# A change to a kernel

A Trainium2 kernel in raw Bass. Each change is traced through the code before it is run; then its result is given, and at the end why.

## The inputs

From the reference program:

~~~python
D_MODEL = 2048
BATCH = 1
SEQ = 256
DEPTH = 2
GRID_W = 64
CTX_LEN = 256
D_MLSTM = D_MODEL // 2
N_MLSTM_HEADS = 4
MLSTM_HEAD_DIM = D_MLSTM // N_MLSTM_HEADS
MLSTM_CHUNK = 64
QK_CONV = 3
N_DIR = 2
D_POOL = D_MODEL - D_MLSTM
POOL_WINDOWS = (2, 4, 8, 16)
N_POOL_GROUPS = len(POOL_WINDOWS)
POOL_GROUP_DIM = D_POOL // N_POOL_GROUPS
N_GATE = 2 * N_DIR * N_MLSTM_HEADS
N_IN_EVEN = 5 * D_MLSTM + N_GATE + 2 * D_POOL
EVEN_SPLITS = (D_MLSTM, 2 * D_MLSTM, 3 * D_MLSTM, 4 * D_MLSTM, 5 * D_MLSTM,
               5 * D_MLSTM + N_GATE, 5 * D_MLSTM + N_GATE + D_POOL)
D_SGU = D_MODEL
N_SGU_HEADS = 8
SGU_HEAD_DIM = D_SGU // N_SGU_HEADS
SGU_CHUNK = 128
N_IN_ODD = 3 * D_SGU
N_EVEN = (DEPTH + 1) // 2
N_ODD = DEPTH // 2
DEEPNORM_ALPHA = (2.0 * DEPTH) ** 0.25
DEEPNORM_BETA = (8.0 * DEPTH) ** -0.25
LN_EPS = 1e-5
DEPTH_2 = 1
PLE_DIM = 256
RMS_EPS = 1e-6
N_HEADS = 16
QK_NOPE_DIM = 128
QK_ROPE_DIM = 64
V_HEAD_DIM = 128
QK_HEAD_DIM = QK_NOPE_DIM + QK_ROPE_DIM
def setup_inputs(seed=0):
    out = dict(first_inputs(seed))
    for name, value in second_inputs(seed + 1).items():
        if name != "x":
            out[name + "_2"] = value
    return out
def setup_inputs(seed=0):
    import zlib
    import numpy as np
    out = dict(_drawn_inputs(seed))
    spreads = {}
    factors = {'ctx': 2.855,
     'conv_qk': 2.719,
     'b_igate': 64.0,
     'mh_norm_g': 5.963,
     'pool_scale': 4.221,
     'sgu_ln_g': 4.774,
     'sgu_ln_b': 7.933,
     'b_sp': 3.501,
     'b_gate_2': 8.0,
     'q_norm_2': 4.816,
     'kv_norm_2': 3.941,
     'b_rg_a_2': 64.0,
     'b_rg_x_2': 64.0,
     'ple_norm_2': 26.025,
     'conv_b_2': 5.63,
     'ffn_norm_2': 2.923}
    for name, (base, spread) in spreads.items():
        noise = np.random.default_rng([zlib.crc32(name.encode()), seed]).standard_normal(out[name].shape)
        drawn = base * np.exp(spread * noise) if base else spread * noise
        out[name] = __import__('jax').numpy.asarray(drawn.astype(out[name].dtype))
    for name, factor in factors.items():
        out[name] = (out[name] * factor).astype(out[name].dtype)
    return out
~~~

## The kernel

This version passes the check below. Parts that the changes do not touch are left out, as marked.

~~~python
from contextlib import ExitStack
import numpy as np
import concourse.bass as bass
from concourse import mybir
F32 = mybir.dt.float32
F32R = mybir.dt.float32r
U32 = mybir.dt.uint32
F16 = mybir.dt.float16
ALU = mybir.AluOpType
ACT = mybir.ActivationFunctionType
AX = mybir.AxisListType.X
P = 128
T = 256
D = 2048
KC = D // P
# ... lines 16 to 19 left out
TILES = 4
# ... lines 21 to 37 left out
VEC = [("ada_b", 96), ("pln_g", 32), ("pln_b", 32), ("conv_q", 24), ("conv_k", 24), ("mh_g", 8), ("pool_s", 8),
# ... lines 39 to 55 left out
STAGES = [
    ("first", "N" * 36, 1, 0, "D"),
# ... lines 58 to 66 left out
    ("out0", "NNP" * 6 + "NPNPNN", 1, 1, "D"),
    ("v1", "NNPNNPNNPNNP" * 2, 1, 1, "D"),
# ... lines 69 to 92 left out
K0 = {"o": 4, "zm": 8, "up": 12, "out0": 8, "z1": 8}
# ... lines 94 to 100 left out
def plan():
    u = n = p = td = ta = t = 0
    out = {}
    for name, pattern, iters, tiles, eng in STAGES:
        s = Stage()
        s.name, s.pattern, s.iters, s.tiles, s.eng = name, pattern, iters, tiles, eng
        s.u0, s.n0, s.p0, s.t0, s.td, s.ta = u, n, p, t, td, ta
# ... lines 108 to 122 left out
PLAN, N_UNITS, N_SPLIT = plan()
# ... lines 124 to 130 left out
TURNS = {"v1": BY_GROUP, "cc": BY_GROUP, "wo": LAST_GROUP, "pq": LAST_GROUP}
LO_DVE = {"v1": (1,), "cc": (1,)}
# ... lines 133 to 138 left out
def program(nc, A, out):
    with ExitStack() as ctx:
# ... lines 141 to 154 left out
        mod = fixed("mod", [P, 96, 2], F32)
# ... lines 156 to 168 left out
        bank = [ctx.enter_context(nc.psum_tensor(f"bank{i}", [P, 512], F32)) for i in range(8)]
        sems = {}
        def S(name):
            if name not in sems:
                sems[name] = ctx.enter_context(nc.semaphore(name))
            return sems[name]
        slot_loaded = [S(f"slot_loaded{i}") for i in range(RING)]
        hi_done, lo_done, half_done = S("hi_done"), S("lo_done"), S("half_done")
        plain_done = S("plain_done")
        tile_free = {"D": S("tile_free_dve"), "A": S("tile_free_act")}
        def V(name, i=0, n=1):
            return vec[:, VOFF[name] + i:VOFF[name] + i + n]
        def C(name, a=0, b=None):
            w = dict(CON)[name]
            return con[:, COFF[name] + a:COFF[name] + (w if b is None else b)]
# ... lines 184 to 190 left out
        xl = [zone("xl_hi", 0, [P, KC, T], F32R), zone("xl_lo", 16, [P, KC, T], F32R)]
# ... lines 192 to 225 left out
        accs = {"out0": acc3, "v1": acc4, "z1": acc5}
# ... lines 227 to 292 left out
        SPLITS = {
            "out0": (xl, y0, "y0_hi", 0, "y0_ready", 2),
            "v1": (xl, tx, "xm1_hi", 0, "xm1", 0), "out1": (yh, uu, "y1_hi", 0, "y1_ready", 2),
            "cc": (xl, rt, "n2_hi", 0, "n2", 0), "ro": (ry, yr, "ry_hi", 0, "ry_ready", 0),
# ... lines 297 to 300 left out
        def _(sp):
# ... lines 302 to 310 left out
            for s in ORDER:
                L = len(s.pattern)
                def load(u, pos, it, first):
                    uu_ = s.u0 + pos
                    if first:
# ... lines 316 to 335 left out
        def iterations(eng, s, body, mid=None, peel=0):
            if s.iters > 1:
                cuts = sorted({0, peel, s.iters - 1} | (set() if mid is None else {mid[0]}))
                for a, b in zip(cuts, cuts[1:]):
                    if mid is not None and a == mid[0]:
                        mid[1]()
                    if b - a == 1:
                        body(a, False)
                        continue
                    with eng.Fori(a, b) as it:
                        body(it, False)
            body(s.iters - 1, True)
        @block.gpsimd
        def _(pool):
# ... lines 350 to 358 left out
            for s in ORDER[1:]:
                if s.npi:
# ... lines 361 to 365 left out
                    def body(it, last):
# ... lines 367 to 381 left out
                    body(0, False)
                    if iters > 1:
                        with pool.Fori(1, iters) as it:
                            body(it, False)
# ... lines 386 to 388 left out
        def _(pe):
# ... lines 390 to 396 left out
            def two_units(s, mv):
                for j, g in TURNS[s.name]:
                    n, f = s.n0 + j, g // 2
                    b = (2 * n + f) % NBUF
                    if g % 2 == 0:
                        pe.wait_ge(lo_done, 2 * n + f + 1)
                    if j == 0:
                        moving_ready(s.name, g)
                    if g == 0:
                        pe.wait_ge(tile_free[s.eng], s.base + j + 1)
                    for k in range(GR * g, GR * (g + 1)):
                        for w, x in ((hb, 0), (hb, 1), (lb, 0)):
                            mm = pe.matmul(bank[(s.t0 + j) % TILES][:, 0:T], w[b][:, (k % 8) * P:(k % 8 + 1) * P],
                                           mv[x][:, k, :], start=(k == 0 and w is hb and x == 0),
                                           stop=(k == KC - 1 and w is lb))
                    if j == 0 and g % 2 == 1:
                        mm.then_inc(half_done, 1)
                    if j == 1 and g == NG - 1:
                        mm.then_inc(half_done, 2)
            def n_unit(s, movs, per_tile, it, j):
                n_tiles = s.tiles // len(movs)
                n = s.n0 + j + it * s.npi
                for f in range(2):
                    b = (2 * (s.n0 + j) + f) % NBUF
                    pe.wait_ge(lo_done, 2 * n + f + 1)
                    for i in range(8 * f, min(8 * f + 8, n_tiles * per_tile)):
                        t, k = i // per_tile, i % per_tile
                        if s.name == "pg" and j == 0 and k == 3 * GR:
                            ple_sums(0, 3)
                        if s.name in SPLITS and isinstance(it, int) and it == 0 and j == 0 and k % GR == 0:
                            moving_ready(s.name, k // GR)
                        tile = [(j * n_tiles + t) * len(movs) + m for m in range(len(movs))]
                        if k == 0:
                            pe.wait_ge(tile_free[s.eng], s.base + tile[-1] + 1 + it * (s.npi * s.tiles))
                        for w, x in ((hb, 0), (hb, 1), (lb, 0)):
                            for m, mv in enumerate(movs):
                                mm = pe.matmul(bank[(s.t0 + tile[m]) % TILES][:, 0:T],
                                               w[b][:, (i % 8) * P:(i % 8 + 1) * P], mv[x][:, k, :],
# ... lines 435 to 445 stand in the diff
            def o_tokens():
                s = PLAN["o"]
                pe.wait_ge(tile_free["D"], TILES + s.td)
                for j in range(s.npi):
                    n = s.n0 + j
                    for f in range(2):
                        u = (2 * n + f) % NBUF
                        pe.wait_ge(lo_done, 2 * n + f + 1)
                        for q in range(2):
                            k = 4 * (j % 4) + 2 * f + q
                            for w_, x in ((hb, 0), (hb, 1), (lb, 0)):
                                for t in range(2):
                                    mm = pe.matmul(bank[(s.t0 + 2 * (j // 4) + t) % TILES][:],
                                                   xl[x][:, k, t * P:(t + 1) * P], w_[u][:, q * 512:(q + 1) * 512],
                                                   start=(k == 0 and w_ is hb and x == 0),
                                                   stop=(k == KC - 1 and w_ is lb))
                        mm.then_inc(half_done, 1)
            def run(name, movs=None, per_tile=KC, extra=None, mid=None, early=False):
                s = PLAN[name]
                if s.td and name not in ("wo", "pq"):
                    pe.wait_ge(tile_free["D"], TILES + s.td)
                if s.ta and not early:
                    pe.wait_ge(tile_free["A"], TILES + s.ta)
                def body(it, last):
                    j = 0
                    for pos, kind in enumerate(s.pattern):
                        if kind == "P":
                            continue
                        if name not in TURNS or j > 1:
                            n_unit(s, movs, per_tile, it, j)
                        elif j == 0:
                            two_units(s, movs[0])
                        if extra is not None:
                            extra(it, j)
                        j += 1
                iterations(pe, s, body, mid, 1 if name in SPLITS else 0)
# ... lines 482 to 502 left out
            def keep(n, b):
                for _ in range(n):
                    pe.matmul(bank[b][:, 0:T], ident, con[:, 0:T], start=True, stop=True, skip_group_check=True)
# ... lines 506 to 533 left out
            def both_sets(dst, w, b, i, mvs, k, first, last):
                for w_, x in ((w[0], 0), (w[0], 1), (w[1], 0)):
                    for m, mv in enumerate(mvs):
                        mm = pe.matmul(dst[:, m * T:(m + 1) * T], w_[b][:, (i % 8) * P:(i % 8 + 1) * P], mv[x][:, k, :],
                                       start=(first and w_ is w[0] and x == 0 and m == 0), stop=(last and w_ is w[1]),
# ... lines 539 to 542 left out
            for n, (kind, g, i) in enumerate(FIRST):
# ... lines 544 to 550 left out
                for f in range(2):
                    b = (2 * n + f) % NBUF
                    pe.wait_ge(lo_done, 2 * n + f + 1)
                    for i in range(8 * f, 8 * f + 8):
                        mm = both_sets(bank[i % 4], (hb, lb), b, i, (xl, xc), GR * g + i // 4,
# ... lines 556 to 558 left out
            for f in range(2):
                b = (2 * n + f) % NBUF
                pe.wait_ge(lo_done, 2 * n + f + 1)
                for i in range(8 * f, 8 * f + 8):
                    mm = both_sets(bank[7], (hb, lb), b, i, (xl, xc), i, i == 0, i == KC - 1)
# ... lines 564 to 577 left out
            run("v", [xl, xc], extra=lambda it, j: v_transposes(j + 1))
            ada_sum(0)
# ... lines 580 to 586 left out
            run("k", [xl, xc], extra=lambda it, j: v_transposes(j + 5) if j < 3 else None)
            ada_sum(1)
# ... lines 589 to 595 left out
            run("q", [xl])
            o_tokens()
            run("zm", [xl], early=True)
            run("up", [xl])
            ada_sum(2)
            run("zp", [xl])
# ... lines 602 to 631 left out
                pe.wait_ge(S("probs_ready"), i + 1)
                if i >= 2:
                    pe.wait_ge(S("h_half") if d == 0 else S("h_tok"), hd)
                for c in range(2):
                    tiles = ([0, 1, 2], [0, 1, 2, 3])[c] if d == 0 else ([0, 1, 3, 2], [0, 1, 3])[c]
                    for n, t in enumerate(tiles):
                        mm = pe.matmul(bank[2 * (i % 2) + c][:, 0:257], pt[i % 2][:, t, c * P:(c + 1) * P], vv[:, t, hd, :],
                                       start=(n == 0), stop=(n == len(tiles) - 1), skip_group_check=True)
                mm.then_inc(S("num_done"), 1)
            def turn_head(g):
                pe.wait_ge(S("head_norm"), g + 1)
                if g:
                    pe.wait_ge(S("head_y"), g)
                for c in range(2):
                    for t in range(2):
                        mm = pe.transpose(bank[4][:, c * T + t * P:c * T + (t + 1) * P], hk[:, g, t, c * P:(c + 1) * P],
                                          ident)
                mm.then_inc(S("h_turned"), 1)
            pe.wait_ge(S("qk_silu"), 2)
            pe.wait_ge(S("v_tok"), 8 + 1)
            pe.wait_ge(S("scan_in"), 2)
            pe.wait_ge(S("bc_kept"), NH)
            scores(0)
            pe.wait_ge(S("y0"), 2)
            prob_value(0)
            scores(1)
            prob_value(1)
            prob_value(2)
            scores(2)
            prob_value(3)
            prob_value(4)
            prob_value(5)
            scores(3)
            prob_value(6)
            turn_head(0)
# ... lines 667 to 677 stand in the diff
            feature_sum(sq1, bank[6][:, 0:T], "lnv_in", 1, "lnv_sum")
            run("u1", [xl])
            pe.wait_ge(S("v1_norm"), NG)
            for g in range(8):
                if g >= 2:
                    pe.wait_ge(S("v1_tok"), g - 1)
                for i in range(4):
                    j = 4 * g + i
                    mm = pe.transpose(bank[5 + g % 2][:, i * P:(i + 1) * P], vf[:, j % 16, (j // 16) * P:(j // 16 + 1) * P],
                                      ident)
                mm.then_inc(S("v1_tp"), 1)
            w = slot_wait("wsp")
            pe.wait_ge(S("v1_tok"), 8)
            for c in range(KC):
                b = bank[4 + c % 4]
                if c >= 4:
                    pe.wait_ge(S("sgu_read"), c - 3)
                for t in range(2):
                    mm = pe.matmul(b[:, t * P:(t + 1) * P], vt1[:, t, c * P:(c + 1) * P],
                                   w[:, (c // 2) * P:(c // 2 + 1) * P], start=True, stop=True, skip_group_check=True)
                mm.then_inc(S("sgu_done"), 1)
            run("z1", [xl])
            ada_sum(5)
            run("out1", [yh])
            acc_sum(bank[5][:, 0:T], 3, "ln1_sum")
            keep(5, 6)
            feature_sum(sq0, bank[6][:, 0:T], "ln1_in", 1, "ln1_sum")
            keep(20, 5)
            rot = con2[:, C2OFF["rot"]:C2OFF["rot"] + 128]
            def between_c(it, j):
                if j == 2:
                    feature_sum(rq, bank[7][:, 0:T], "rms_in", 1, "rms_sum")
                if j == 6:
                    feature_sum(csq[:, 0:4, :], bank[5][:, 0:T], "csq", 1, "c_sum")
# ... lines 712 to 714 left out
            run("cc", [xl], extra=between_c)
            keep(8, 6)
# ... lines 717 to 722 left out
            run("uk", [ckv], per_tile=4, extra=between_v)
# ... lines 724 to 740 left out
            run("uq", [cq], per_tile=6, extra=between_q)
# ... lines 742 to 789 left out
            run("xr", [xl], extra=lambda it, j: rnn_gates(j - 2) if j >= 2 else None)
            rnn_gates(KC - 2)
            rnn_gates(KC - 1)
            run("ga", [xl])
            run("yr", [xl])
            run("gr", [xl])
            run("ro", [ry])
            run("wo", [mt])
            run("pq", [ry], extra=lambda it, j: acc_sum(bank[7][:, 0:T], 4, "rms_sum") if j == 0 else None)
# ... lines 799 to 816 left out
            for r in range(2):
# ... lines 818 to 832 left out
                if r == 0:
                    with pe.Fori(0, 9) as it:
                        for j in range(4):
                            n_unit(s, [xl], KC, it, j)
                    gates_tp()
                    g = 0
                    for it in range(9, 16):
                        for j in range(4):
                            n_unit(s, [xl], KC, it, j)
# ... lines 842 to 844 left out
                else:
                    n_unit(s, [xl], KC, 0, 0)
                    pe.wait_ge(S("acc_used"), 2)
                    build(0, 0)
                    n_unit(s, [xl], KC, 0, 1)
                    n_unit(s, [xl], KC, 0, 2)
                    build(1, 1)
                    n_unit(s, [xl], KC, 0, 3)
                    with pe.Fori(1, 16) as it:
                        for j in range(4):
                            n_unit(s, [xl], KC, it, j)
# ... lines 856 to 858 left out
                last_bank = (PLAN[f"peer_u{r}"].t0 + I2 - 1) % TILES
# ... lines 860 to 862 left out
                def body(it, first, r=r, s=s, last_bank=last_bank):
                    for j in range(4):
                        n = s.n0 + j + it * 4
                        pe.wait_ge(S("wr_ready"), r * I2 + j + 1 + it * 4)
                        for f in range(2):
                            b = (2 * (s.n0 + j) + f) % NBUF
                            pe.wait_ge(lo_done, 2 * n + f + 1)
                            for c in range(8):
                                cc = 8 * f + c
                                if first and j == 0 and cc == 2 * last_bank:
                                    pe.wait_ge(tile_free["A"], TILES + s.ta)
                                o = bank[cc // 2][:, (cc % 2) * T:(cc % 2 + 1) * T]
                                for w_, x in ((hb, 0), (hb, 1), (lb, 0)):
                                    mm = pe.matmul(o, w_[b][:, c * P:(c + 1) * P], wr[j % 2][:, x, :],
                                                   start=(first and j == 0 and cc % 2 == 0 and w_ is hb and x == 0),
                                                   stop=False, skip_group_check=True)
                            mm.then_inc(half_done, 1)
                body(0, True)
                with pe.Fori(1, s.iters) as it:
                    body(it, False)
# ... lines 883 to 885 left out
            for j in range(2):
                for f in range(2):
# ... lines 888 to 891 left out
                    for t in range(4):
# ... lines 893 to 895 left out
                        for k in range(2):
                            for w, x in ((hb, 0), (hb, 1), (lb, 0)):
                                mm = pe.matmul(pp_tile(i),
                                               w[b][:, (2 * t + k) * P:(2 * t + k + 1) * P], pt_r[:, x, k, :],
                                               start=(k == 0 and w is hb and x == 0), stop=(k == 1 and w is lb),
# ... lines 901 to 907 left out
            run("pg", [xc], extra=pg_extra, early=True)
            acc_sum(bank[7][:, 0:T], 5, "rms_sum")
        @block.scalar
        def _(act):
# ... lines 912 to 918 left out
            def ahead(s, j, it, last):
# ... lines 920 to 924 left out
                elif not last:
                    u = s.u0 + s.npos[0]
                    hi(n, (u % RING, u // RING + 1 + (it + 1) * (L // RING), s.n0 + s.npi))
                else:
                    u = first_n_after(s)
                    if u is not None :
# ... lines 931 to 942 left out
            def run(name, evac=None, first=(), mid=None, table=None, led=False):
                s = PLAN[name]
                if table is not None:
                    act.preload_act_table(table)
                def body(it, last):
                    for j in range(s.npi):
                        if j or not led:
                            ahead(s, j, it, last)
                        if evac is not None:
                            act.wait_ge(half_done, NBUF + 2 * (s.n0 + j + it * s.npi) + 2)
                            i = j + it * s.npi
                            evac(i, bank[(s.t0 + j) % TILES][:, 0:T]).then_inc(tile_free["A"], 1)
                        if first and isinstance(it, int) and it == 0 and j < len(first):
                            first[j]()
                iterations(act, s, body, mid, 1 if first else 0)
# ... lines 958 to 966 left out
            s0 = PLAN["first"]
            def ada_row(b):
                act.activation(arow[:, b, :], bank[4 + b][0:4, :], ACT.Copy).then_inc(S("ada_rows"), 1)
            def x_hi(g):
                for m, (pair, src) in enumerate(((xl, tl_), (xc, tc_))):
# ... lines 972 to 999 left out
            run("k", first=(alpha_x,))
# ... lines 1001 to 1007 left out
            for j in range(s.npi):
                ahead(s, j, 0, True)
                if j % 4 == 3:
                    act.wait_ge(half_done, NBUF + 2 * (s.n0 + j) + 2)
                    for t in range(2):
                        for q in range(2):
                            act.activation(sigo[:, t, j // 4 * 2 + q, :],
                                           bank[(s.t0 + 2 * (j // 4) + t) % TILES][:, q * T:(q + 1) * T], ACT.Sigmoid
# ... lines 1016 to 1040 left out
            def y_hi(g):
                act.wait_ge(S("y0"), g + 1)
                act.activation(flat(xl[0][:, g * GR:(g + 1) * GR, :]), flat(y0[:, g * GR:(g + 1) * GR, :]), ACT.Copy
# ... lines 1044 to 1062 left out
            run("out0")
            ahead(PLAN["v1"], 0, 0, False)
            by_group(sq0, h, ACT.Square, "ln0_c", 0, "ln0_in")
            root(rstd[:])
            by_group(xl[0], tx, ACT.Copy, "xm1_tmp", 0, "xm1_hi")
            run("v1", led=True)
# ... lines 1069 to 1079 left out
            by_group(xl[0], rt, ACT.Copy, "rms_t", 0, "n2_hi")
# ... lines 1081 to 1089 left out
            run("cc", first=(none, lambda: by_group(rq, h, ACT.Square, "h_ready", 0, "rms_in"),
                             lambda: root(rstd1[:]), none, none, lambda: c_square(1, 0, 4, 0), none, none, lambda: root(rstd[:]),
                                           lambda: c_hi(1, 0, 4, 0)), led=True)
            run("uk", first=(lambda: c_square(2, 5, 11, 4), none, lambda: root(rstd[:]),
# ... lines 1094 to 1111 left out
            def n1_hi(g):
                act.wait_ge(S("n1_t"), g + 1)
                act.activation(flat(xl[0][:, g * GR:(g + 1) * GR, :]), flat(n1[:, g * GR:(g + 1) * GR, :]), ACT.Copy
                               ).then_inc(S("n1_hi"), 1)
            run("ao", first=(none, none, none, lambda: n1_hi(0), none, none, lambda: n1_hi(1), none, none,
# ... lines 1117 to 1120 left out
            def rnn_sigmoids(c):
                act.wait_ge(S("rg_done"), c + 1)
                b = bank[5 + c % 2]
                act.activation(b[:, 0:T], b[:, 0:T], ACT.Sigmoid, bias=V("b_ra", c))
                act.activation(b[:, T:2 * T], b[:, T:2 * T], ACT.Sigmoid, bias=V("b_rx", c)).then_inc(S("rg_r"), 1)
# ... lines 1126 to 1143 left out
            def gate_bias(i):
                return V("b_gate", i) if isinstance(i, int) else vec[:, bass.ds(VOFF["b_gate"] + i, 1)]
            s = PLAN["ga"]
            for j in range(s.npi):
# ... lines 1148 to 1155 left out
                ps = bank[(s.t0 + j) % TILES][:, 0:T]
                act.activation(ps, ps, ACT.Sigmoid, bias=V("b_gate", j)).then_inc(S("ga_gate"), 1)
# ... lines 1158 to 1170 left out
            def pu_hi(g):
                group_hi(xl[0], n2, "pu_t", "pu_hi", g)
            run("ro", first=(none,) * 5 + (lambda: mix_hi(0), none, none, none, lambda: mix_hi(1), none, none, none,
# ... lines 1174 to 1176 left out
            run("wo", first=(none,) * 5 + (lambda: x2_hi(0), none, none, none, lambda: x2_hi(1), none, none, none,
# ... lines 1178 to 1180 left out
            run("pq", first=(none, lambda: rms(2), none, none, lambda: pu_hi(0), none, none, lambda: pu_hi(1), none, none,
# ... lines 1182 to 1190 left out
            for r in range(2):
# ... lines 1192 to 1195 left out
                def u_plain(it, s=s):
                    for j in range(4):
                        ahead(s, j, it, False)
                        act.wait_ge(half_done, NBUF + 2 * (s.n0 + j + it * 4) + 2)
                        act.activation(at_chunk(W, j + it * 4), bank[(s.t0 + j) % TILES][:, 0:T],
                                       ACT.Gelu_apprx_tanh).then_inc(tile_free["A"], 1)
                def u_beside(it, j, s=s, r=r):
# ... lines 1203 to 1206 left out
                    ps = bank[(s.t0 + j) % TILES]
# ... lines 1208 to 1225 left out
                def v_body(it, last, r=r, s=s):
                    for j in range(4):
                        act.wait_ge(half_done, NBUF + 2 * (s.n0 + j + it * 4) - 2)
                        if last and j == 3:
# ... lines 1230 to 1232 left out
                        ahead(s, j, it, last)
# ... lines 1234 to 1265 left out
            def ple_gate(j):
                act.wait_ge(S("ple_scaled"), j + 1)
                ps = bank[(s.t0 + j) % TILES][:, 0:T]
# ... lines 1269 to 1280 left out
        def _(dve):
            seq_sem = S("dve_seq")
            seq = [0, 0]
            def go(ins):
                seq[0] += 1
                return ins.then_inc(seq_sem, 1)
            def sync():
                dve.wait_ge(seq_sem, seq[1] + seq[0])
            def chunks(body, name=None):
                for c in range(KC):
                    body(c)
                    if name is not None and c % GR == GR - 1:
                        event(name)
            def loop(n, per, body):
                if n == 1:
                    body(0)
                    return
                start = seq[0]
                with dve.Fori(0, n) as it:
                    seq[1] = it * per
                    body(it)
# ... lines 1302 to 1317 left out
            def ada_start(b):
                if b in (1, 2):
                    dve.wait_ge(S("ada_sum"), b)
                go(dve.memset((acc, acc, acc, acc3, acc4, acc5)[b][:], 0.0)); sync()
            def ada_only(name):
                s = PLAN[name]
                def body(it):
                    for j in range(s.npi):
                        ada(s, j, it)
                loop(s.iters, 0, body)
            def run(name, evac, per=0, after=None):
                s = PLAN[name]
                def body(it):
                    for j in range(s.npi):
                        ada(s, j, it)
                        for tl in range(s.tiles):
                            f = 1
                            if s.tiles > 2 or name == "uq":
                                f = ((tl + 1) * PER_TILE[name] - 1) // 8
                            if tl == 0 or s.tiles > 2 or name == "uq":
                                dve.wait_ge(half_done, NBUF + 2 * (s.n0 + j + it * s.npi) + f + 1)
                            i = j * s.tiles + tl + it * (s.npi * s.tiles)
                            evac(i, bank[(s.t0 + j * s.tiles + tl) % TILES][:, 0:T], j * s.tiles + tl
                                 ).then_inc(tile_free["D"], 1)
                        if after is not None and j in after:
                            after[j]()
                loop(s.iters, per, body)
            def at(t, i, a=None, b=None):
                w = t.shape[2]
                a, b = 0 if a is None else a, w if b is None else b
# ... lines 1348 to 1350 left out
            def vcol(name, i):
                return V(name, i) if isinstance(i, int) else vec[:, bass.ds(VOFF[name] + i, 1)]
            def mcol(i, s):
                return mod[:, i, s:s + 1] if isinstance(i, int) else \
                    mod[:, bass.ds(i, 1), s:s + 1].rearrange("p a s -> p (a s)")
            def lo(pair, src, hi_name, value, done):
                dve.wait_ge(S(hi_name), value)
                dve.tensor_tensor(pair[1], src, pair[0].bitcast(F32), ALU.subtract).then_inc(S(done), 1)
            def lo_group(name, g):
                pair, src, hi_name, before, done, n = SPLITS[name]
                dve.wait_ge(S(hi_name), before + g + 1)
                dve.tensor_tensor(group(pair[1], g), group(src, g), group(pair[0], g).bitcast(F32), ALU.subtract
                                  ).then_inc(S(done + "_dve"), 1)
            def lo_rest(name):
                for g in range(SPLITS[name][5], NG):
                    lo_group(name, g)
            def unit_lo(name, j):
                s = PLAN[name]
                n = s.n0 + j
                if j - 1 not in LO_DVE[name]:
                    dve.wait_ge(lo_done, 2 * n)
                for f in range(2):
                    b = (2 * n + f) % NBUF
                    dve.wait_ge(hi_done, 2 * n + f + 1)
                    dve.tensor_tensor(lb[b][:], ring[(s.u0 + s.npos[j]) % RING][:, f * HALF:(f + 1) * HALF],
                                      hb[b][:].bitcast(F32), ALU.subtract).then_inc(lo_done, 1)
            def log1p(z, w, w2, acc):
                go(dve.tensor_scalar(w, z, 2.0, None, ALU.add)); sync()
                go(dve.reciprocal(w, w)); sync()
                go(dve.tensor_tensor(w, w, z, ALU.mult)); sync()
                go(dve.tensor_tensor(w2, w, w, ALU.mult)); sync()
                go(dve.tensor_scalar(acc, w2, 1.0 / 15, None, ALU.mult)); sync()
                for k in range(6, 0, -1):
                    go(dve.scalar_tensor_tensor(acc, acc, 1.0 / (2 * k + 1), w2, ALU.add, ALU.mult)); sync()
                go(dve.scalar_tensor_tensor(acc, acc, 1.0, w, ALU.add, ALU.mult)); sync()
                go(dve.tensor_scalar(acc, acc, 2.0, None, ALU.mult)); sync()
            def inv_sqrt(dst, total, n, eps):
                go(dve.tensor_scalar(dst, total, 1.0 / n, eps, ALU.mult, ALU.add))
                event("var_ready")
                dve.wait_ge(S("root_done"), events["var_ready"])
# ... lines 1391 to 1397 stand in the diff
                                             ALU.mult, ALU.add).then_inc(S(centred), 1)
                dve.wait_ge(S(centred), NG)
                if meanwhile is not None:
                    meanwhile()
# ... lines 1402 to 1407 stand in the diff
                    event(name)
                    if behind is not None and g:
                        lo_group(behind, g - 1)
                if behind is not None:
                    lo_group(behind, NG - 1)
            def acc_start():
                go(dve.memset(hacc[:], 0.0)); sync()
            def add_acc(x, s, i):
                dve.wait_ge(tile_free["D"], TILES + s.td + i)
                return dve.tensor_tensor(hacc[:], hacc[:], x, ALU.add)
            def add_square(x, s, i):
                sync()
                dve.wait_ge(tile_free["D"], TILES + s.td + i)
                go(dve.tensor_tensor(hsq[:], x, x, ALU.mult)); sync()
                return dve.tensor_tensor(hacc[:], hacc[:], hsq[:], ALU.add)
            def acc_done(s):
                dve.wait_ge(tile_free["D"], TILES + s.td + s.npi * s.iters * s.tiles)
                event("h_acc")
            def event(name):
                sync()
                dve.memset(tick[:], 0.0).then_inc(S(name), 1)
                dve.wait_ge(S(name), events.setdefault(name, 0) + 1)
                events[name] += 1
            events = {}
            for i, (sem_, n) in enumerate(((half_done, NBUF), (tile_free["D"], TILES), (tile_free["A"], TILES),
                                           (S("v_tok"), 1), (S("g_done"), 2), (S("g_used"), 2),
                                           (S("init"), 1))):
                dve.memset(rstd[:, i:i + 1], 0.0).then_inc(sem_, n)
            dve.wait_ge(S("cond_ready"), 2)
            dve.tensor_tensor(ch[:, :, 2:4], cond[:], ch[:, :, 0:2].bitcast(F32), ALU.subtract).then_inc(S("cond_lo"), 1)
            def modulated(g):
                dve.wait_ge(S("ada_cols"), g + 1)
                if g == 0:
                    dve.wait_ge(S("vec_in"), 16)
                for b, first, one in ((0, 16, 1.0), (1, 0, 0.0)):
                    cols = bank[6][:, 16 * b:16 * b + 16].rearrange("p (c s) -> p c s", s=4)
                    part = mod[:, first + GR * g:first + GR * (g + 1), :]
                    bias = V("ada_b", first + GR * g, GR).unsqueeze(2).to_broadcast([P, GR, 2])
# ... lines 1446 to 1454 left out
            def x_lo(g):
                for m, (pair, src) in enumerate(((xl, tl_), (xc, tc_))):
# ... lines 1457 to 1473 left out
            ada_start(0)
# ... lines 1475 to 1491 left out
            def v_step(j):
# ... lines 1493 to 1495 left out
                for m in range(2):
                    dve.tensor_copy(vst[:, j, m, :], bank[(sv.t0 + 2 * j + m) % TILES][:, 0:T]
# ... lines 1498 to 1536 left out
            def k_body(it):
                for j in range(s.npi):
                    ada(s, j, it)
                    dve.wait_ge(half_done, NBUF + 2 * (s.n0 + j + it * s.npi) + 2)
                    for m in range(2):
                        conv3("conv_k", kk, it * s.npi + j, bank[(s.t0 + 2 * j + m) % TILES][:, 0:T], T - m * T
# ... lines 1543 to 1545 left out
            ada_start(1)
# ... lines 1547 to 1549 left out
            ada_start(2)
# ... lines 1551 to 1559 left out
            dve.wait_ge(S("ada_sum"), 3)
            go(dve.tensor_tensor(mod[:, 32:48, 0], bank[4][:, 96:112], V("ada_b", 32, KC), ALU.add))
            go(dve.tensor_tensor(mod[:, 48:64, 0], bank[4][:, 80:96], V("ada_b", 48, KC), ALU.add))
            go(dve.scalar_tensor_tensor(mod[:, 64:80, 0], bank[4][:, 64:80], 1.0, V("ada_b", 64, KC), ALU.add, ALU.add))
# ... lines 1564 to 1582 left out
            for c in range(8):
                go(dve.scalar_tensor_tensor(silp[:, c, :], bank[c // 2][:, (c % 2) * T:(c % 2 + 1) * T],
                                            V("pool_s", c), silp[:, c, :], ALU.mult, ALU.mult))
# ... lines 1586 to 1644 left out
            def head_y(g):
                dve.wait_ge(S("h_turned"), g + 1)
                for c in range(2):
                    go(dve.scalar_tensor_tensor(silm[:, 2 * g + c, :], bank[4][:, c * T:(c + 1) * T], V("mh_g", 2 * g + c),
# ... lines 1649 to 1654 left out
            h_math(0)
            probs(2)
            probs(3)
            h_math(1)
            h_math(2)
            head_stats(0)
            probs(4)
            h_math(3)
            probs(5)
            h_math(4)
            head_stats(1)
            h_math(5)
            head_stats(2)
            probs(6)
            head_norm(0)
            probs(7)
            head_norm(1)
            h_math(6)
            head_norm(2)
            head_y(0)
            h_math(7)
            head_y(1)
            head_stats(3)
            head_y(2)
            head_norm(3)
            head_y(3)
            lo_rest("out0")
            dve.wait_ge(S("ax0"), 1)
            def residual(name, col):
                s = PLAN[name]
                acc_start()
                def evac(i, ps, _):
                    go(dve.scalar_tensor_tensor(at(h, i), ps, mcol(col + i, 0), at(h, i), ALU.mult, ALU.add)); sync()
                    return add_acc(at(h, i), s, i)
                run(name, evac, per=4)
# ... lines 1690 to 1711 stand in the diff
                return dve.tensor_copy(at(vf, i), ps)
            run("v1", v1_evac, per=0, after={c: (lambda c=c: scaled_h(c)) for c in range(KC)})
            acc_done(PLAN["v1"])
            def body(c):
                go(dve.tensor_scalar(vf[:, c, :], vf[:, c, :], V("sgu_g", c), V("sgu_b", c), ALU.mult, ALU.add))
            layer_norm(vf, (bank[5], bank[6]), "lnv_sum", "lnv_c", body, "v1_norm")
            for g in range(8):
                dve.wait_ge(S("v1_tp"), g + 1)
                dve.tensor_copy(vt1[:, g // 4, (g % 4) * 512:(g % 4 + 1) * 512], bank[5 + g % 2][:]
                                ).then_inc(S("v1_tok"), 1)
            slot_sp = ring[PLAN["wsp"].u0 % RING]
            dve.wait_ge(tile_free["A"], TILES + PLAN["z1"].ta)
            for c in range(KC):
                b_sp = slot_sp[:, HALF + (c // 2) * P:HALF + (c // 2 + 1) * P]
                dve.wait_ge(S("sgu_done"), c + 1)
                dve.tensor_tensor(vst1[:, c % 2, :].rearrange("p (n t) -> p n t", n=2),
                                  bank[4 + c % 4][:, 0:T].rearrange("p (n t) -> p n t", n=2), bc(b_sp, 2), ALU.add
                                  ).then_inc(S("sgu_read") if c < KC - 1 else plain_done, 1)
                if c < KC - 1:
                    dve.wait_ge(S("sgu_read"), c + 1)
                else:
                    dve.wait_ge(plain_done, PLAN["wsp"].p0 + 1)
                go(dve.tensor_tensor(uu[:, c, :], uu[:, c, :], vst1[:, c % 2, :], ALU.mult))
            sync()
            go(dve.tensor_copy(acc5[:], acc4[:])); sync()
            s = PLAN["z1"]
            for g in range(NG):
                for j in range(GR * g, GR * (g + 1)):
                    ada(s, j, 0)
                dve.wait_ge(tile_free["A"], TILES + PLAN["z1"].ta + GR * (g + 1))
# ... lines 1742 to 1748 stand in the diff
                go(dve.tensor_tensor(mod[:, 64:80, 0], V("pln_g", 16, KC), V("attn_n", 0, KC), ALU.mult))
                go(dve.tensor_tensor(mod[:, 48:64, 0], V("pln_b", 16, KC), V("attn_n", 0, KC), ALU.mult))
            def body(c):
                go(dve.tensor_scalar(rt[:, c, :], h[:, c, :], mcol(64 + c, 0), mcol(48 + c, 0), ALU.mult, ALU.add))
            sync()
            cc_vectors()
            layer_norm(h, (bank[5], bank[6]), "ln1_sum", "ln1_c", body, "rms_t", lambda: unit_lo("cc", 1), "cc")
            for c in range(KC):
                go(dve.tensor_scalar(h[:, c, :], h[:, c, :], V("pln_g", 16 + c), V("pln_b", 16 + c), ALU.mult, ALU.add))
                if c % GR == GR - 1:
                    event("h_ready")
            def normed(i, g, dst, name):
                dve.wait_ge(S("rms_sum"), i)
                inv_sqrt(rstd[:], bank[7][:, 0:T], D, RMS_EPS)
                def body(c):
                    go(dve.scalar_tensor_tensor(at(dst, c), at(h, c), vcol(g, c), rstd[:], ALU.mult, ALU.mult))
                chunks(body, name)
            dve.wait_ge(S("rms_sum"), 1)
            inv_sqrt(rstd1[:], bank[7][:, 0:T], D, RMS_EPS)
            assert events["var_ready"] == VAR_RMS1
            def c2(name):
                return con2[:, C2OFF[name]:C2OFF[name] + dict(CON2)[name]]
            def c_ready(n):
                dve.wait_ge(tile_free["D"], TILES + PLAN["cc"].td + n)
                event("c_evac")
            def c_norm(i, bk, a, n, name):
                dve.wait_ge(S("c_sum"), i)
                inv_sqrt(rstd[:], bk[:, 0:T], n * P, RMS_EPS)
                for c in range(n):
                    go(dve.scalar_tensor_tensor(cr[:, a + c, :], cr[:, a + c, :], V(name, c), rstd[:],
                                                ALU.mult, ALU.mult))
                event("c_norm")
            def c_lo(i, a, n, dst):
                lo([cn[0][:, dst:dst + n, :], cn[1][:, dst:dst + n, :]], cr[:, a:a + n, :], "cn_hi", i, "cn_ready")
# ... lines 1783 to 1849 left out
            go(dve.scalar_tensor_tensor(lam_s[:], V("lam", 0, KC), -1.0, V("lam", 0, KC), ALU.mult, ALU.max))
# ... lines 1851 to 1860 left out
            def n1_make(g):
                for c in range(g * GR, (g + 1) * GR):
                    go(dve.scalar_tensor_tensor(n1[:, c, :], h[:, c, :], V("attn_n", c), rstd1[:], ALU.mult, ALU.mult))
                event("n1_t")
            def n1_lo(g):
                lo([group(xl[0], g), group(xl[1], g)], group(n1, g), "n1_hi", g + 1, "n1_ready")
# ... lines 1867 to 1881 left out
            go(dve.tensor_scalar(s1, V("lam", 0, KC), -1.0, 0.0, ALU.mult, ALU.max)); sync()
# ... lines 1883 to 1945 left out
            def add_h(i, ps, _):
                go(dve.tensor_tensor(ps, ps, at(h, i), ALU.add)); sync()
                go(dve.tensor_scalar(at(h, i), ps, 1.0, None, ALU.mult))
                go(dve.tensor_scalar(at(x2, i), ps, V("ffn_n", i), None, ALU.mult)); sync()
# ... lines 1950 to 1960 left out
            def n2_make(g):
                for c in range(g * GR, (g + 1) * GR):
                    go(dve.scalar_tensor_tensor(n2[:, c, :], h[:, c, :], V("ffn_n", c), rstd[:], ALU.mult, ALU.mult))
                event("pu_t")
            def n2_lo(g):
                lo([group(xl[0], g), group(xl[1], g)], group(n2, g), "pu_hi", g + 1, "pu_ready")
# ... lines 1967 to 2052 left out
            for r in range(2):
# ... lines 2054 to 2079 left out
                def u_gate(u, built, n, r=r, s=s):
# ... lines 2081 to 2086 left out
                    dve.tensor_tensor(w_, bank[(s.t0 + u) % TILES][:, 0:built * TG], w_, ALU.mult
# ... lines 2088 to 2123 left out
                for b in range(8):
                    go(dve.tensor_tensor(flat(h[:, 2 * b:2 * b + 2, :]), flat(h[:, 2 * b:2 * b + 2, :]), bank[b][:],
                                         ALU.add))
                    if r == 1 and b % 2:
                        sync()
                        for c in range(2 * b - 2, 2 * b + 2):
                            go(dve.tensor_scalar(rt[:, c, :], h[:, c, :], V("ple_n", c), None, ALU.mult))
# ... lines 2131 to 2182 left out
def layout(a):
    f = np.float32
    w = np.zeros((N_UNITS, P, UNIT), f)
    def put(name, ns, ps=None):
        s = PLAN[name]
        if ns is not None:
            at = [s.u0 + it * len(s.pattern) + p for it in range(s.iters) for p in s.npos]
            w[at[:len(ns)], :, :ns.shape[2]] = ns
        if ps is not None:
# ... lines 2192 to 2205 left out
    put("first", lead)
# ... lines 2207 to 2221 left out
    put("out0", units(np.concatenate([w0[m:], w0[:m]])), ada[4, 8:16])
    wo = a["w_in_odd"][0]
    put("u1", units(wo[:, 0:D]))
    put("v1", units(wo[:, D:2 * D]), ada[5, 0:8])
# ... lines 2226 to 2260 left out
    v = {"ada_b": a["ada_b"], "pln_g": a["post_ln_g"], "pln_b": a["post_ln_b"],
# ... lines 2262 to 2285 left out
~~~

## The check

Each version is built for the chip and then run in the instruction-level simulator with its race detector on. The run must end, and the outputs must be finite and agree with the reference within bounds. A version can fail by a data race, a semaphore race, a deadlock, NaN or inf, wrong values, a read of memory that it has not written, or a refusal by the build. The simulator fills memory that was never written with NaN and refuses most reads of bytes that still belong to an earlier tile. The race detector takes semaphore waits and drains, with what follows from them, as order. Queue order serves between TensorE's matmuls and transposes, except in the row-tile case below; on another engine it does not order a compute instruction's write after an earlier compute instruction's read, whatever the distance. It also counts as data races, when nothing orders them, two engines on one PSUM bank and 32-partition quadrant, reads included; two matmuls from different row tiles of one tiling mode into one bank and quadrant; and two Pool instructions in which different Q7 cores both read or both write the same 16 partitions, the cores being counted from each operand's start partition. A wait on an engine's compute instruction covers its earlier compute instructions. Most reads of SBUF or PSUM bytes last written under another tensor's name are refused, padding included.

## Change 1, to the kernel above

~~~diff
--- before.py
+++ after.py
@@ -435,11 +435,11 @@
                                                start=(k == 0 and w is hb and x == 0),
                                                stop=(k == per_tile - 1 and w is lb))
                     mm.then_inc(half_done, 1)
-            def ada_sum(b):
+            def ada_sum(b, first=0, last=KC):
                 name, n = (("v", 8), ("k", 16), ("up", 4), ("out0", 8), ("v1", 8), ("z1", 8))[b]
                 pe.wait_ge(plain_done, PLAN[name].p0 + n)
                 a = accs.get(name, acc)
-                for c in range(KC):
+                for c in range(first, last):
                     mm = pe.matmul(bank[4][:, 64 + b * KC + c:65 + b * KC + c], a[:, c * P:(c + 1) * P],
                                    ones[:, 0:1], start=True, stop=True, skip_group_check=True)
                 mm.then_inc(S("ada_sum"), 1)
@@ -667,11 +667,12 @@
             prob_value(7)
             for g in range(1, NH):
                 turn_head(g)
-            run("out0", [xl], extra=lambda it, j: ada_sum(3) if j == 14 else None)
+            run("out0", [xl])
             acc_sum(bank[5][:, 0:T], 1, "ln0_sum")
-            keep(5, 6)
+            ada_sum(3, 0, 8)
             feature_sum(sq0, bank[6][:, 0:T], "ln0_in", 1, "ln0_sum")
-            keep(20, 7)
+            ada_sum(3, 8, KC)
+            keep(15, 7)
             run("v1", [xl])
             acc_sum(bank[5][:, 0:T], 2, "lnv_sum")
             keep(5, 6)
@@ -1391,7 +1392,7 @@
                 go(dve.reciprocal(dst, dst)); sync()
             def group(t, g):
                 return t[:, g * GR:(g + 1) * GR, :]
-            def layer_norm(x, total, sum_sem, centred, each, name, meanwhile=None, behind=None):
+            def layer_norm(x, total, sum_sem, centred, each, name, meanwhile=None, behind=None, amid=None):
                 dve.wait_ge(S(sum_sem), 1)
                 for g in range(NG):
                     dve.scalar_tensor_tensor(group(x, g), bc(total[0][:, 0:T], GR), -1.0 / D, group(x, g),
@@ -1402,6 +1403,8 @@
                 dve.wait_ge(S(sum_sem), 2)
                 inv_sqrt(rstd[:], total[1][:, 0:T], D, LN_EPS)
                 for g in range(NG):
+                    if amid is not None and g == 2:
+                        amid()
                     go(dve.tensor_tensor(group(x, g), group(x, g), bc(rstd[:], GR), ALU.mult)); sync()
                     for c in range(g * GR, (g + 1) * GR):
                         each(c)
@@ -1690,22 +1693,28 @@
                 acc_done(s)
             ada_start(3)
             residual("out0", 32)
-            dve.wait_ge(S("ada_sum"), 4)
-            go(dve.tensor_tensor(mod[:, 64:80, 0], bank[4][:, 112:128], mod[:, 64:80, 0], ALU.add)); sync()
-            go(dve.tensor_tensor(mod[:, 64:80, 1], mod[:, 64:80, 0], V("pln_g", 0, KC), ALU.mult))
-            go(dve.tensor_tensor(mod[:, 48:64, 1], mod[:, 64:80, 0], V("pln_b", 0, KC), ALU.mult)); sync()
-            go(dve.tensor_tensor(mod[:, 48:64, 1], mod[:, 48:64, 1], mod[:, 48:64, 0], ALU.add)); sync()
+            def ln0_mod(i):
+                a, b = 8 * i, 8 * i + 8
+                dve.wait_ge(S("ada_sum"), 4 + i)
+                go(dve.tensor_tensor(mod[:, 64 + a:64 + b, 0], bank[4][:, 112 + a:112 + b], mod[:, 64 + a:64 + b, 0], ALU.add))
+                sync()
+                go(dve.tensor_tensor(mod[:, 64 + a:64 + b, 1], mod[:, 64 + a:64 + b, 0], V("pln_g", a, 8), ALU.mult))
+                go(dve.tensor_tensor(mod[:, 48 + a:48 + b, 1], mod[:, 64 + a:64 + b, 0], V("pln_b", a, 8), ALU.mult)); sync()
+                go(dve.tensor_tensor(mod[:, 48 + a:48 + b, 1], mod[:, 48 + a:48 + b, 1], mod[:, 48 + a:48 + b, 0], ALU.add))
+                sync()
             def body(c):
                 go(dve.tensor_scalar(tx[:, c, :], h[:, c, :], mcol(64 + c, 1), mcol(48 + c, 1), ALU.mult, ALU.add))
             def v1_start():
-                ada_start(4)
                 acc_start()
                 unit_lo("v1", 1)
-            layer_norm(h, (bank[5], bank[6]), "ln0_sum", "ln0_c", body, "xm1_tmp", v1_start, "v1")
+                ln0_mod(0)
+            layer_norm(h, (bank[5], bank[6]), "ln0_sum", "ln0_c", body, "xm1_tmp", v1_start, "v1",
+                       lambda: ln0_mod(1))
             go(dve.tensor_scalar(mod[:, 64:80, 0], V("pln_g", 0, KC), ALPHA, None, ALU.mult))
             go(dve.tensor_scalar(mod[:, 48:64, 0], V("pln_b", 0, KC), ALPHA, None, ALU.mult)); sync()
             def scaled_h(c):
                 go(dve.tensor_scalar(h[:, c, :], h[:, c, :], mcol(64 + c, 0), mcol(48 + c, 0), ALU.mult, ALU.add))
+            ada_start(4)
             def v1_evac(i, ps, _):
                 sync()
                 go(dve.tensor_tensor(hacc[:], ps, hacc[:], ALU.add))
@@ -1742,7 +1751,7 @@
                 go(dve.tensor_tensor(group(uu, g), group(uu, g), group(zz, g), ALU.mult))
                 event("y1")
             lo_rest("out1")
-            dve.wait_ge(S("ada_sum"), 5)
+            dve.wait_ge(S("ada_sum"), 6)
             go(dve.tensor_tensor(mod[:, 80:96, 0], bank[4][:, 144:160], V("ada_b", 80, KC), ALU.add)); sync()
             residual("out1", 80)
             def cc_vectors():
~~~

### Trace

1. The hunks, in order.
- H1: `ada_sum` gains `first`, `last`; each call writes `bank[4]` columns `64 + b*KC + c` for its range and increments `ada_sum` once.
- H2 (TensorE): `ada_sum(3)` leaves the `out0` extra; `ada_sum(3, 0, 8)` replaces `keep(5, 6)`, `ada_sum(3, 8, KC)` follows `feature_sum`, `keep(20, 7)` becomes `keep(15, 7)`. Touches `bank[4]`, `acc3`, `plain_done`, `ada_sum`.
- H3, H4 (VectorE): `layer_norm` gains `amid`, called at `g == 2` of the second loop.
- H5: the `mod` update becomes `ln0_mod(i)`, waiting for `ada_sum` 4 and 5; `ada_start(4)` moves from `v1_start` to just before `run("v1", ...)`. Touches `bank[4]`, `mod`, `acc4`, `ada_sum`.
- H6: the wait before `mod[:, 80:96, 0]` goes from 5 to 6.

2. Counts of `ada_sum`. The printed increments on TensorE are `ada_sum(0)`, `(1)`, `(2)`, giving 3, then `ada_sum(5)` after `run("z1")`. No `ada_sum(4)` is printed; `acc5` is seeded by `tensor_copy(acc5[:], acc4[:])`. Before: `ada_sum(3)` gave 4 and `ada_sum(5)` gave 5, which agrees with the old waits 4 and 5. After: the halves give 4 and 5, `ada_sum(5)` gives 6. The waits are `4 + i` = 4, 5 and then 6. `ada_sum(5)` writes columns 64 + 80 = 144 to 159, and H6 reads `bank[4][:, 144:160]`. One engine increments in matmul order, so each value has one meaning. `ada_start` waits on `ada_sum` only for `b in (1, 2)`, unchanged.

3. Columns and indices. For b = 3 the first half writes `bank[4]` columns 112 to 119, the second 120 to 127. `ln0_mod(0)` reads `112:120` and updates `mod[64:72]`, `mod[48:56]`; `ln0_mod(1)` reads `120:128` and updates `mod[72:80]`, `mod[56:64]`. `GR` is not printed as a number; `4 * (j % 4)`-style use, `cols ... s=4` and `f = g // 2` with `KC = 16` point to GR = 4, NG = 4. Then `body(c)` for g = 0, 1 uses c = 0 to 7, served by `ln0_mod(0)`; g = 2, 3 use c = 8 to 15, after `amid()`. Each `ln0_mod` ends in `sync()`, so the pointer scalars are complete before use. The values are the same as before.

4. TensorE order after the change:
 a. `acc_sum(bank[5], 1, "ln0_sum")`, making `ln0_sum` 1.
 b. `ada_sum(3, 0, 8)`: eight matmuls into `bank[4]`, `ada_sum` = 4.
 c. `feature_sum(sq0, bank[6], "ln0_in", 1, "ln0_sum")`, making `ln0_sum` 2. Its body is left out; its arguments name `ln0_in` as the wait.
 d. `ada_sum(3, 8, KC)`: its only wait is `pe.wait_ge(plain_done, PLAN["out0"].p0 + 8)`, the same value already met in b; eight more matmuls into `bank[4]`, `ada_sum` = 5.

5. VectorE order inside `layer_norm`:
 a. wait `ln0_sum` ≥ 1; four centring instructions, each incrementing `ln0_c`; `dve.wait_ge(S(centred), NG)`.
 b. `meanwhile()`: `acc_start()`, `unit_lo("v1", 1)`, then `ln0_mod(0)`, which waits `ada_sum` ≥ 4 and reads `bank[4][:, 112:120]`.
 c. wait `ln0_sum` ≥ 2, `inv_sqrt`, groups 0 and 1, then `ln0_mod(1)`.

6. Is the read in 5b ordered against the writes in 4d? Both are in `bank[4]` on all 128 partitions, so every quadrant is shared. The columns are disjoint, but the Trainium skill, page "PSUM — Partial Sum Buffer", states that two engines on one bank and quadrant collide even at different addresses, and the check counts that as a data race.
- Read after the writes of 4d: this needs `ada_sum` ≥ 5 or a later TensorE signal. `ln0_mod(0)` waits for 4, and `ln0_sum` ≥ 1 comes from 4a. `unit_lo` waits on `lo_done` ≥ 2n and `hi_done` for unit 1 of `v1`. The ScalarE `hi` body is left out, but those splits feed `two_units`; a chain through `half_done` could reach at most `out0` units, or `v1` work that lies after 4d and itself needs `xm1` from the groups after 5b, which would be a cycle. So the read is not after 4d.
- Read before the writes of 4d: TensorE must wait on something that follows the read. The wait in 4c is `ln0_in`, produced by `by_group(sq0, h, ACT.Square, "ln0_c", 0, "ln0_in")`, which follows `ln0_c`. Those increments are in 5a, ahead of `ln0_mod(0)` on VectorE. `plain_done` at `p0 + 8` belongs to the `ada` calls inside `residual("out0", 32)`, also earlier. The read increments only `dve_seq`, on which no printed TensorE line waits.
Nothing orders the pair in either direction. In the old code the single read followed the whole of `ada_sum(3)` through the wait for 4. This is a PSUM bank conflict that holds on every schedule.

7. `ln0_mod(1)` against TensorE. It waits for 5, which covers 4b and 4d. The next TensorE users of `bank[4]` are the `sgu` matmuls behind `v1_tok` ≥ 8, a VectorE signal far later. `run("v1")` uses banks `% TILES`, 0 to 3; `keep(15, 7)` uses bank 7. Closed by the wait for 5.

8. 4b against earlier readers of `bank[4]`. `head_y(3)` reads it, and precedes the `ada` calls of `out0` on VectorE; the `plain_done` wait at the head of `ada_sum` covers it, as a wait on an engine's compute instruction covers its earlier compute instructions. The `ada` body is left out. `acc3` is complete under the same wait.

9. Deadlock? `ln0_mod(0)` needs 4b, which needs only 4a and `plain_done`. `ln0_mod(1)` needs 4d, which needs 4c, which needs `ln0_in` from 5a. None depends on `run("v1")`, so TensorE reaches 4d before it waits for `xm1`. No cycle appears.

10. `ada_start(4)`. The memset of `acc4` with its `sync()` now stands directly before `run("v1", ...)`, whose `ada(s, j, it)` calls are the first printed-stage users of `acc4`. It is still written before it is read. The move also puts it after the reads of `acc3` in 4d, through the wait for 5, which would matter if the two share space; the allocation is left out.

11. Removed `keep(5, 6)` and shorter `keep`. `keep` holds no wait and no increment, and `bank[6]` is then written by `feature_sum`. `start=True` in 4d clears written-bits of `bank[4]` only, not data, and no accumulation group is open there. All new operands are fp32 with one PSUM input per VectorE instruction; no space is added.

12. Weighing. Counts, indices and progress hold. The one fault is step 6: the VectorE read of `bank[4][:, 112:120]` and the TensorE writes of columns 120 to 127 have no semaphore path between them. It rests on printed waits, with the body of `feature_sum` among the unseen pieces. The forecast is a data race on PSUM bank 4.

Verdict before the run: it fails with a data race (chance of passing: 5 in 100).

### Result

The version failed with a data race.

~~~text
PsumBankConflict: PSUM bank conflict (core 0): PE WRITE(bank4) and the earlier DVE READ(bank4) both use PSUM bank 4, partitions 0-31, and nothing orders them: the earlier instruction is DVE instruction #572 and engine PE is only synchronized with DVE instructions through #568.
Prior Instruction I-28390 : DVE TensorTensor wait:S[ada_sum]>=4 out=[dt.float32@mod_64_set+128:[[192, 128], [2, 8]]] in=[dt.float32@bank4_set+112:[[512, 128], [1, 8]], dt.float32@mod_64_set+128:[[192, 128], [2, 8]]] op=AluOpType.add  update:S[dve_seq]++1
Current Instruction I-8076 :  PE Matmult wait:S[plain_done]>=49 out=[dt.float32@bank4_set+120:[[512, 128], [1, 1]]] in=[dt.float32@con_63_set+128:[[896, 128], [1, 1]], dt.float32@ada_acc3_107_set+1024:[[2048, 128], [1, 128]]] start_tensor_calc=True stop_tensor_calc=True tile_size=(128, 128) tile_position=(0, 0) 
~~~

## Trying a fix

Step 6 found this. DVE #572 is the `ada_sum` >= 4 read at `bank4_set+112`; the PE write is column 120, first of `ada_sum(3, 8, KC)`. #568 fits the last centring, followed by one memset and two `unit_lo` subtractions. The read must precede centring.

~~~diff
--- before.py
+++ after.py
@@ -1708,5 +1708,5 @@
                 acc_start()
                 unit_lo("v1", 1)
-                ln0_mod(0)
+            ln0_mod(0)
             layer_norm(h, (bank[5], bank[6]), "ln0_sum", "ln0_c", body, "xm1_tmp", v1_start, "v1",
                        lambda: ln0_mod(1))
~~~

`ln0_mod(0)` now runs before `layer_norm`, so its read precedes the `ln0_c` increments; `ln0_in` carries that order to TensorE before the second half. The new wait for `ada_sum` 4 ahead of centring needs only `acc_sum` and `plain_done`, so no cycle appears. Counts and space stay unchanged. Left-out bodies and the moved `ada_start(4)` could still hide a fault, but the case looks strong. Chance of passing: 90 in 100.

The patched version passed the check.

The run confirms that moving `ln0_mod(0)` ahead of `layer_norm` cures the fault; the patched version was not run on a chip. "The read must precede centring" is too strong: it need only be ordered against the second half's writes, before or after them. A VectorE signal after the read, awaited before `ada_sum(3, 8, KC)`, would order it before; left where it stood, after centring, with a wait for `ada_sum` 5, the read would come after. Centring now waits for the first half and its `mod` arithmetic, an overlap given up.

## Why change 1 failed

The rule is the check's: two engines on one PSUM bank and quadrant need an order, reads included. The Trainium skill, page "PSUM — Partial Sum Buffer", says the same of the chip: disjoint columns still collide, with an error status and wrong reads. A chip would be harmed whenever the two overlap in time (not run). In the original kernel the single read waited for all sixteen matmuls.

The trace in hindsight. Step 6 decided it, naming the pair that the message reports. Step 7 holds for this version. The message settles the doubt of steps 4 and 12 about the left-out `feature_sum`: the waits before the second half do not reach the read. Step 3 inferred `GR` = 4 from usage. Steps 8 and 10 rested on the left-out `ada` body and allocation; the patched version keeps `ada_sum(3, 0, 8)` on `bank[4]` and the moved `ada_start(4)`, so the checker accepts both. The trace named no second fault, and the run of the patched version showed none.

To carry over. When one PSUM producer is split into halves, each with its own semaphore value and its own reader on another engine, check whether the read of the first half is ordered against the writes of the second. Disjoint columns of one bank and quadrant do not separate them.
